# A change to a kernel

A Trainium2 kernel in raw Bass. Each change is traced through the code before it is run; then its result is given, and at the end why.

## The inputs

From the reference program:

~~~python
D_MODEL = 1024
BATCH = 1
SEQ = 128
DEPTH = 2
DEC_BATCH = 1
DEC_SEQ = 512
PAST_LEN = 128
GRID_W = 64
N_MIXERS = 2
N_MLA_LAYERS = (DEPTH + 1) // 2
N_NAT_LAYERS = DEPTH // 2
MLA_HEADS = 16
MLA_NOPE_DIM = 64
MLA_ROPE_DIM = 32
MLA_V_DIM = 64
MLA_Q_LORA = 384
MLA_KV_LORA = 256
MLA_IN_DIM = MLA_Q_LORA + MLA_KV_LORA + MLA_ROPE_DIM
MLA_SCALE = (MLA_NOPE_DIM + MLA_ROPE_DIM) ** -0.5
ROPE_THETA = 10000.0
NAT_HEADS = 16
NAT_HEAD_DIM = D_MODEL // NAT_HEADS
NAT_SCALE = NAT_HEAD_DIM ** -0.5
WIN_H = 8
WIN_W = 16
Q_COLS = WIN_W
K_COLS = 2 * WIN_W
N_COL_BLOCKS = GRID_W // Q_COLS
N_EXPERTS = 16
N_GROUPS = 4
EXPERTS_PER_GROUP = N_EXPERTS // N_GROUPS
TOPK_GROUPS = 1
TOP_K = 2
D_EXPERT = 256
Q_BLOCK = 128
NORM_EPS = 1e-6
NEG_INF = -1e30
kernel_name = 'hybrid_mla_natten_grouped_moe_diffusion_step'
~~~

The reference program's inputs, by name, type and shape:

~~~text
x_prompt: float32 [1, 128, 1024]
x_sample: float32 [1, 512, 1024]
cache_mla_ckv: float32 [1, 1, 128, 256]
cache_mla_krope: float32 [1, 1, 128, 32]
cache_nat_k: float32 [1, 1, 128, 16, 64]
cache_nat_v: float32 [1, 1, 128, 16, 64]
c: float32 [1, 1024]
c_ctx: float32 [1024]
w_ada: float32 [2, 1024, 6144]
b_ada: float32 [2, 6144]
norm_mix: float32 [2, 1024]
norm_ffn: float32 [2, 1024]
norm_final: float32 [1024]
mla_w_in: float32 [1, 1024, 672]
mla_q_norm: float32 [1, 384]
mla_w_uq: float32 [1, 384, 1536]
mla_kv_norm: float32 [1, 256]
mla_w_ukv: float32 [1, 256, 2048]
mla_w_o: float32 [1, 1024, 1024]
nat_w_qkv: float32 [1, 1024, 3072]
nat_rpb: float32 [1, 16, 15, 31]
nat_w_o: float32 [1, 1024, 1024]
w_router: float32 [1024, 16]
router_bias: float32 [16]
moe_w_gate: float32 [2, 16, 1024, 256]
moe_w_up: float32 [2, 16, 1024, 256]
moe_w_down: float32 [2, 16, 256, 1024]
~~~

## The kernel

This version passes the check below. Parts that the changes do not touch are left out, as marked.

~~~python
from contextlib import ExitStack
import numpy as np
import concourse.bass as bass
from concourse import mybir
F32 = mybir.dt.float32
I32 = mybir.dt.int32
U32 = mybir.dt.uint32
ALU = mybir.AluOpType
ACT = mybir.ActivationFunctionType
AXX = mybir.AxisListType.X
P = 128
D = 1024
KD = D // P
NT = 5
CTX = 4
TOK = NT * P
DEPTH = 2
GRID_W, ROWS = 64, 8
H = 16
NOPE, ROPE, VD = 64, 32, 64
QD = NOPE + ROPE
QL, KVL = 384, 256
IN_DIM = QL + KVL + ROPE
MLA_SCALE = float(QD) ** -0.5
NAT_SCALE = 64.0 ** -0.5
E, G4, DE = 16, 4, 256
EPS = 1e-6
NEG = -1e30
LOCAL = 256
KEY0 = [0, 64, 192, 256]
VARIANT = [0, 1, 1, 2]
TOEP = 63
TSTART = [31, 23, 15]
TLEN = (TOEP - 15) * 8
XTILES = 9
MAXT = E + XTILES
SLOTS = (MAXT + 1) * P
NH = 768
MZ = 1340
C_ID, C_TRI, C_ONE = 0, 128, 256
C_MASK = 384
C_COS, C_SIN = 896, 960
C_TOK = 1024
# ... lines 44 to 46 left out
C_EPS = 1073
C_EVEN = 1074
NCONST = 1078
def constants():
# ... lines 51 to 53 left out
    c[:, C_TRI:C_TRI + P] = p[:, None] < p[None, :]
    c[:, C_ONE:C_ONE + P] = 1.0
    qc, kc = p // ROWS, np.arange(LOCAL) // ROWS
    for n, (q0, k0) in enumerate(((0, 0), (48, 32))):
        q, k = q0 + qc[:, None], k0 + kc[None, :]
        start = np.clip(q - 8, 0, GRID_W - 16)
        c[:, C_MASK + n * LOCAL:C_MASK + (n + 1) * LOCAL] = np.where((k >= start) & (k < start + 16), 0.0, NEG)
    inv = (10000.0 ** (-np.arange(8, dtype=np.float32) / 8)).astype(np.float32)
    for t in range(4):
        n = t * P + p
        ang = np.stack([(n % ROWS)[:, None] * inv, (n // ROWS)[:, None] * inv], 1).astype(np.float32)
        c[:, C_COS + 16 * t:C_COS + 16 * t + 16] = np.cos(ang).reshape(P, 16)
        c[:, C_SIN + 16 * t:C_SIN + 16 * t + 16] = np.sin(ang).reshape(P, 16)
# ... lines 67 to 73 left out
def build(nc, a, o):
    with ExitStack() as ctx:
        def sem(name):
            return ctx.enter_context(nc.semaphore(name))
        def sb(name, n, parts=P, dt=F32):
            return ctx.enter_context(nc.sbuf_tensor(name, [parts, n], dt))
        const = sb("const", NCONST)
        X = sb("resid", NT * D)
        W = sb("weights", 3 * 4096)
        HT = sb("ht", KD * TOK)
        R = sb("rows", 6 * D)
        BIG = sb("big", 20480)
# ... lines 86 to 89 left out
        st = sb("stats", 160)
# ... lines 91 to 95 left out
        PS = ctx.enter_context(nc.psum_tensor("PS", [P, 8 * 512], F32))
# ... lines 97 to 99 left out
        def x_(t):
            return X[:, t * D:(t + 1) * D]
        def row(i):
            return R[:, i * D:(i + 1) * D]
        def w_(slot, k, n):
            return W[:, slot * 4096:slot * 4096 + k * n].rearrange("p (k n) -> p k n", k=k)
        def big(off, n, k=None):
            assert off + n <= 20480
            v = BIG[:, off:off + n]
            return v if k is None else v.rearrange("p (k n) -> p k n", k=k)
        def bank(b, n=512, at=0):
            return PS[:, b * 512 + at:b * 512 + at + n]
        hT = HT[:, :].rearrange("p (k t) -> p k t", k=KD)
        O = HT[:, :].rearrange("p (t n) -> p t n", t=NT)
        OT = big(0, 5120, KD)
        HB = [big(7296 + i * D, D) for i in range(NT)]
# ... lines 116 to 119 left out
        mv = big(13824, 6144, 6)
# ... lines 121 to 125 left out
        PTm = [R[:, 2560 + i * 640:2560 + (i + 1) * 640] for i in range(2)]
# ... lines 127 to 129 left out
        qT = big(0, 5120, KD)
# ... lines 131 to 138 left out
        Pn = [R[:, 2304 + i * 384:2304 + (i + 1) * 384] for i in range(2)]
        PTn = [R[:, 3072 + i * 384:3072 + (i + 1) * 384] for i in range(2)]
# ... lines 141 to 148 left out
        toep = BIG[0:H, 12416:12416 + 2 * ROWS * TOEP * ROWS].rearrange("h (v r d a) -> h v r d a", v=2, r=ROWS, a=ROWS)
        rpbs = BIG[0:H, 4500:4500 + 31 * 15].rearrange("h (d r) -> h d r", r=15)
        zero = big(3400, D)
        def ada_bias(i):
            return rt[0:2, 0:1024] if 6 <= i < 12 else BIG[0:2, 5632:6656]
        modD = nc.dram_tensor("modrows", [DEPTH, 2, 6 * D], F32).ap()
        toepD = nc.dram_tensor("toeplitz", [16, H, 2 * ROWS, TLEN], F32).ap()
        hD = [nc.dram_tensor(f"hrows{l}", [TOK, D], F32).ap() for l in range(DEPTH)]
        slotD = [nc.dram_tensor(f"slots{l}", [SLOTS, 2], F32).ap() for l in range(DEPTH)]
        yD = nc.dram_tensor("yrows", [MAXT * P, D], F32).ap()
# ... lines 159 to 163 left out
        NORMS = ("m0", "f0", "m1", "f1", "fin")
# ... lines 165 to 167 left out
        STORED = ("f0", "f1", "fin")
        def stored(norm):
            return 16 * NT * (STORED.index(norm) + 1)
        def upto(norm, tiles):
            return NORMS.index(norm) * NT + tiles
# ... lines 173 to 178 left out
        g_mm, g_ed = ({n: sem(f"{n}_{x}") for n in ("win", "uq", "wo0", "vproj", "wo1")} for x in ("done", "taken_dve"))
        g_ea = {n: sem(f"{n}_taken_act") for n in ("win", "uq", "vproj")}
        l_sd, l_rs, l_n, l_tr, l_ta, l_td, l_rope, l_qr, k_rt, k_rc = (sem(n) for n in (
            "lat_sqrt", "lat_rstd", "lat_normed", "lat_transposed", "lat_T_act", "lat_T_dve",
            "k_rope_ready", "q_rope_ready", "krope_transposed", "krope_copied"))
        ATT = (0, 1)
        a_u, a_f = ([sem(f"att{l}_{n}") for l in ATT] for n in ("unit_filled", "unit_free"))
        a_mx, a_ex, a_ri, a_pt, a_pe, a_pv, a_o, o_tr, o_ta, o_td = (sem(f"att_{n}") for n in (
            "max", "exp", "rinv", "pT", "pT_sbuf", "pv", "o", "oT", "oT_act", "oT_dve"))
        def tiles_(l, n):
            return l * H * NT + n
        a_sx = sem("att1_scores_sbuf")
        b_in = [sem(f"bias_in{i}") for i in range(2)]
        b_ok = sem("bias_masked")
        qk_mm, qk_ea, qk_ed = sem("qkT_done"), sem("qkT_act"), sem("qkT_dve")
        kc_in, kc_tr, kc_ta, kc_td = sem("natcache_in"), sem("kcT_transposed"), sem("kcT_act"), sem("kcT_dve")
        ko_tr, ko_ca, ko_cd, ko_out, vs_in = (sem(n) for n in ("kout_transposed", "kout_act", "kout_dve", "kout_stored", "v_shifted"))
        rr_lg, rr_sg, rr_m, rr_cnt, rr_pos, rr_sc, rr_tab = (sem(n) for n in (
# ... lines 197 to 206 left out
        GAP_ADA = 8
        LOADS = [[("ada", 0, j) for j in range(4)] + [("win", 0, 0), ("win", 0, 1), ("ada", 0, 4), ("ada", 0, 5)]
# ... lines 209 to 211 left out
        def ada_bank(i):
            return 6 + i % 2 if i < 6 else 7 if i < 12 else 4 + i % (2 if i < 20 else 4)
        def source(what, l, j):
            return a["ada"][l, j] if what == "ada" else a["ukv"] if what == "ukv" else a[what][j]
        def w_wait(eng, what, l=0, j=0):
            g = 0 if (what, l, j) in LOADS[0] else 1
            n = LOADS[g].index((what, l, j))
            eng.wait_ge(w_in[g][n % 3], 16 * (n // 3 + 1))
            return n % 3
        UNITS = [("K", 0), ("Q", 0)]
# ... lines 222 to 225 left out
        AT = {u: i for i, u in enumerate(UNITS)}
        NS = H * NT
# ... lines 228 to 232 left out
            def bias_in(i):
                sp.dma_start(ada_bias(i), a["adab"][i // 12, i % 12]).then_inc(m_b, 16)
# ... lines 235 to 248 left out
            def static_load(g, n):
                if n >= 3:
                    sp.wait_ge(w_used[g], n - 2)
                src = source(*LOADS[g][n])
                slot = n % 3
                sp.dma_start(W[:, slot * 4096:slot * 4096 + src.shape[1]], src).then_inc(w_in[g][slot], 16)
                ada_out(g, n - 3)
# ... lines 256 to 265 left out
                def load_gu(e, par):
                    sp.dma_start(W[:, par * 4096:(par + 1) * 4096], a["gu"][l][e]).then_inc(e_gw[l][par], 16)
                def load_dn(e, par):
                    at = 2 * 4096 + par * 2048
                    sp.dma_start(W[:, at:at + 2048], a["down"][l][e]).then_inc(e_dw[l][par], 16)
# ... lines 271 to 301 left out
        def _(pool):
            chain = [0]
            def link(ins):
                chain[0] += 1
                ins.then_inc(s_pool, 1)
                pool.wait_ge(s_pool, chain[0])
            def spread(dst, l, cond, m, sm):
                pool.dma_start(dst, bass.AP(modD.tensor, ((l * 2 + cond) * 48 + m) * P, [[0, P], [1, D]])).then_inc(sm, 16)
            def rows_in(s, l, m):
                for c in range(2):
                    spread(row(c), l, c, m + 8, r_ab)
                    spread(row(2 + c), l, c, m, r_ab)
            def gates_in(s, l, m):
                for c in range(2):
                    spread(row(4 + c), l, c, m, r_g)
            def add_shift(s):
                for t in range(NT):
                    pool.wait_ge(n_ha, upto(s, t + 1))
                    pool.tensor_tensor(HB[t][:, 0:NH], HB[t][:, 0:NH], row(2 + t // CTX)[:, 0:NH], ALU.add).then_inc(n_h, 1)
# ... lines 321 to 340 left out
            def rotate(src, dst, t, nh):
                cs, sn = (const[:, c + 16 * t:c + 16 * t + 16].rearrange("p (x i) -> p x i", x=2).unsqueeze(1).to_broadcast([P, nh, 2, 8])
                          for c in (C_COS, C_SIN))
                tm = [ropet[:, n, 0:nh] for n in range(4)]
                x1, x2 = src[:, :, :, 0, :], src[:, :, :, 1, :]
                link(pool.tensor_tensor(tm[0], x1, cs, ALU.mult))
                link(pool.tensor_tensor(tm[1], x2, sn, ALU.mult))
                link(pool.tensor_tensor(tm[2], x1, sn, ALU.mult))
                link(pool.tensor_tensor(tm[3], x2, cs, ALU.mult))
                link(pool.tensor_tensor(dst[:, :, :, 0, :], tm[0], tm[1], ALU.subtract))
                return pool.tensor_tensor(dst[:, :, :, 1, :], tm[2], tm[3], ALU.add)
            def halves(v, nh):
                return v.rearrange("p (h x f i) -> p h x f i", h=nh, x=2, f=2)
            for t in range(4):
                link(rotate(halves(lat[:, t, QL + KVL:IN_DIM], 1), halves(krw[:, t, :], 1), t, 1))
            pool.tensor_copy(krw[:, 5, :], lat[:, CTX, QL + KVL:IN_DIM]).then_inc(l_rope, 1)
            pool.wait_ge(l_n, 10)
            pool.dma_start(o["ckv"], lat[:, CTX, QL:QL + KVL]).then_inc(s_out, 16)
            pool.wait_ge(s_out, 32)
            pool.nop().then_inc(l_qr, 1)
            pool.wait_ge(g_ea["uq"], 10)
            pool.wait_ge(g_ed["uq"], 10)
            for t in range(4):
                v = q[:, t, :].rearrange("p (h n) -> p h n", h=H)[:, :, NOPE:QD].rearrange("p h (x f i) -> p h x f i", x=2, f=2)
                link(rotate(v, v, t, H))
            pool.nop().then_inc(l_qr, 1)
            def combine_gathers(l, nxt):
                for t in range(NT):
                    if t >= 2:
                        pool.wait_ge(x_rdy, upto(nxt, t - 1) - NT)
                    for c in range(2):
                        n = 2 * t + c
                        pool.indirect_dma_start(cy[t % 2][c], None, yD, bass.IndirectOffsetOnAxis(ap=rti[:, n:n + 1], axis=0)).then_inc(c_in[t % 2], 16)
            def attention_1():
                add_shift("m1")
# ... lines 376 to 380 left out
                pool.wait_ge(n_hd, upto("m1", NT))
                for i in range(2):
                    link(pool.memset(biasb[i][:, :, LOCAL:], 0.0))
                def bias_tiles(h):
                    b = biasb[h % 2]
                    if h >= 2:
                        pool.wait_ge(a_sx, 4 * (h - 1))
                    for v in range(3):
                        off = (h * 2 + (v == 1)) * ROWS * TLEN + (TSTART[v] - 15) * ROWS
                        src = bass.AP(toepD.tensor, off, [[H * 2 * ROWS * TLEN, 16], [TLEN, ROWS], [1, LOCAL]])
                        pool.dma_start(b[:, v, 0:LOCAL], src).then_inc(b_in[h % 2], 16)
                    pool.wait_ge(b_in[h % 2], 48 * (h // 2 + 1))
                    for n, v in enumerate((0, 2)):
                        mask = const[:, C_MASK + n * LOCAL:C_MASK + (n + 1) * LOCAL]
                        pool.tensor_tensor(b[:, v, 0:LOCAL], b[:, v, 0:LOCAL], mask, ALU.add).then_inc(b_ok, 1)
                pool.wait_ge(s_toepd, 16 * 16)
                bias_tiles(0)
# ... lines 398 to 402 left out
                pool.wait_ge(g_ed["vproj"], 5)
                pool.dma_start(o["v"], nv[:, CTX, :]).then_inc(s_out, 16)
                pool.wait_ge(ko_out, 16)
                for i in range(3):
# ... lines 407 to 434 left out
                def tokens_in(rows, par):
                    pool.dma_start(info[:, 2 * par:2 * par + 2], slotD[l][rows, :]).then_inc(e_inf[l][par], 16)
                def gates_of(rows, par):
                    pool.dma_start(info[:, 4 + 2 * par:6 + 2 * par], slotD[l][rows, :]).then_inc(e_gt[l][par], 16)
                def rows_of(par):
                    pool.indirect_dma_start(gat[par], None, hD[l], bass.IndirectOffsetOnAxis(
                        ap=info[:, 2 * par:2 * par + 1].bitcast(U32), axis=0)).then_inc(e_gi[l][par], 16)
# ... lines 442 to 473 left out
        def _(pe):
            def transpose(dst, src, n=P):
                return pe.transpose(dst, src, const[0:n, C_ID:C_ID + n])
# ... lines 477 to 510 left out
            def gemm_unit(name, u, n, ks, lhs, rhs, done=None):
                if u >= 2:
                    pe.wait_ge(g_ea[name] if u % 2 == 0 else g_ed[name], u // 2)
                for k in range(ks):
                    ins = pe.matmul(bank(4 + u % 2, n), lhs(k), rhs(k), start=(k == 0), stop=(k == ks - 1))
                ins.then_inc(g_mm[name], 1)
# ... lines 517 to 554 left out
            for j in range(2):
# ... lines 556 to 560 left out
                pe.wait_ge(g_mm["uq"], (j + 1) * 10)
                pe.nop().then_inc(w_used[0], 1)
            w = w_(w_wait(pe, "ukv"), 2, 2048)
            for kt in range(6):
# ... lines 565 to 567 left out
            pe.wait_ge(g_mm["uq"], 44)
            pe.nop().then_inc(w_used[0], 1)
            def mla_pT(s):
                pe.wait_ge(a_ex, tiles_(0, s + 1))
                if s >= 1:
                    pe.wait_ge(a_pe, tiles_(0, s))
                n = NT if s % NT < CTX else 1
                for c in range(n):
                    ins = transpose(bank(4, P, c * P), Pm[s % 2][:, c * P:(c + 1) * P])
                ins.then_inc(a_pt, 1)
            def mla_pv(s):
                h, t = divmod(s, NT)
                pe.wait_ge(a_pe, tiles_(0, s + 1))
                if s >= 1:
                    pe.wait_ge(a_o, tiles_(0, s))
                tiles = list(range(5)) if t < CTX else [5]
                for c, kt in enumerate(tiles):
                    ins = pe.matmul(bank(6, VD), PTm[s % 2][:, c * P:(c + 1) * P], mv[:, kt, h * VD:(h + 1) * VD],
                                    start=(c == 0), stop=(c == len(tiles) - 1))
                ins.then_inc(a_pv, 1)
            pe.wait_ge(k_rc, 1)
            pe.wait_ge(g_ea["uq"], 22)
            pe.wait_ge(g_ed["uq"], 22)
            pe.wait_ge(l_qr, 2)
            for i, u in enumerate(UNITS):
                b = 2 * (i % 2)
                if i >= 2:
                    pe.wait_ge(a_f[0], i - 1)
                h = u[1]
                if u[0] == "K":
                    for kt in range(6):
                        ins = transpose(PS[0:NOPE, b * 512 + kt * P:b * 512 + (kt + 1) * P], kn[:, kt, h * NOPE:(h + 1) * NOPE])
                    ins.then_inc(a_u[0], 1)
                elif u[0] == "Q":
                    for t in range(NT):
                        ins = transpose(PS[0:QD, b * 512 + t * P:b * 512 + (t + 1) * P], q[:, t, h * QD:(h + 1) * QD])
                    ins.then_inc(a_u[0], 1)
                else:
                    t, s = u[2], h * NT + u[2]
                    if t == 0:
                        pe.wait_ge(a_f[0], max(AT["Q", h], AT["K", h]) + 1)
                    lhs = qTh[h % 2][0:QD, t * P:(t + 1) * P]
                    if t < CTX:
                        pe.matmul(bank(b), lhs, kTh[h % 2][0:QD, 0:512], start=True, stop=True)
                        ins = pe.matmul(bank(b + 1, P), lhs, kTh[h % 2][0:QD, 512:640], start=True, stop=True)
                    else:
                        ins = pe.matmul(bank(b, P), lhs, kTh[h % 2][0:QD, 640:768], start=True, stop=True)
                    ins.then_inc(a_u[0], 1)
                    if s >= 1:
                        mla_pT(s - 1)
# ... lines 618 to 648 left out
            def routing(l):
                pe.wait_ge(rr_m, l + 1)
                M = rt[:, MZ:MZ + 96]
                pe.matmul(bank(7, 96), ones, M, start=True, stop=False)
                for n in range(2, NT + 1):
                    pe.matmul(bank(7, 96 - n * E, n * E), ones, M[:, E:96 - (n - 1) * E], start=False, stop=False)
                ins = pe.matmul(bank(7, 80), tri, M[:, E:96], start=False, stop=True)
                ins.then_inc(rr_cnt, 1)
            def moe(l):
                pairs = None
                def rows_T(par, gi):
                    pe.wait_ge(e_gi[l][par], gi)
                    for c in range(KD):
                        ins = transpose(bank(3, P, c * P), gat[par][:, c * P:(c + 1) * P])
                    ins.then_inc(e_tr[l], 1)
                def gateup(par, w_ready, rows_ready):
                    pe.wait_ge(e_gw[l][par], w_ready)
                    pe.wait_ge(e_ta[l], rows_ready)
                    pe.wait_ge(e_td[l], rows_ready)
                    w = w_(par, KD, 512)
                    for k in range(KD):
                        ins = pe.matmul(bank(0), gatT[:, k, :], w[:, k, :], start=(k == 0), stop=(k == KD - 1))
                    ins.then_inc(e_gu[l], 1)
                def acts_T(ready):
                    pe.wait_ge(e_ac[l], ready)
                    for c in range(2):
                        ins = transpose(bank(5, P, c * P), actv[:, c * P:(c + 1) * P])
                    ins.then_inc(e_at[l], 1)
                def down(par, w_ready, acts_ready, free):
                    pe.wait_ge(e_dw[l][par], w_ready)
                    pe.wait_ge(e_ae[l], acts_ready)
                    pe.wait_ge(e_ya[l], free)
                    pe.wait_ge(e_yd[l], free)
                    w = W[:, 8192 + par * 2048:8192 + (par + 1) * 2048].rearrange("p (k n) -> p k n", k=2)
                    for n in range(2):
                        for k in range(2):
                            ins = pe.matmul(bank(1 + n), actT[:, k, :], w[:, k, n * 512:(n + 1) * 512], start=(k == 0), stop=(k == 1))
                    ins.then_inc(e_dn[l], 1)
# ... lines 687 to 723 left out
            for u in range(16):
# ... lines 725 to 729 left out
                if u >= 2:
                    pe.wait_ge(qk_ea if u % 2 == 0 else qk_ed, u // 2)
                b = (2, 0)[u % 2]
                m = u % 4
# ... lines 734 to 737 left out
                if u % 4 == 3:
                    pe.wait_ge(qk_mm, u + 1)
                    pe.nop().then_inc(w_used[1], 1)
            for j in range(2):
                w = w_(w_wait(pe, "qkv", 0, 4 + j), KD, 512)
                for t in range(NT):
                    gemm_unit("vproj", j * NT + t, 512, KD, lambda k: hT[:, k, t * P:(t + 1) * P], lambda k: w[:, k, :])
                if j == 0:
                    pe.wait_ge(qk_ea, 8)
                    pe.wait_ge(qk_ed, 8)
                    for c in range(KD):
                        ins = transpose(bank(0, P, c * P), kT[:, c, 512:640])
                    ins.then_inc(ko_tr, 1)
                pe.wait_ge(g_mm["vproj"], (j + 1) * NT)
                pe.nop().then_inc(w_used[1], 1)
            def nat_scores(s):
                h, t = divmod(s, NT)
                if s >= 4:
                    pe.wait_ge(a_f[1], s - 3)
                r, hp = (h % 2) * 64, h // 2
                lhs = qT[r:r + 64, hp, t * P:(t + 1) * P]
                if t < CTX:
                    pe.matmul(bank(s % 4, LOCAL), lhs, kT[r:r + 64, hp, KEY0[t]:KEY0[t] + LOCAL], start=True, stop=True)
                    ins = pe.matmul(bank(s % 4, P, LOCAL), lhs, kcT[r:r + 64, hp, :], start=True, stop=True)
                else:
                    ins = pe.matmul(bank(s % 4, P), lhs, kT[r:r + 64, hp, 512:640], start=True, stop=True)
                ins.then_inc(a_u[1], 1)
            def nat_pT(s):
                pe.wait_ge(a_ex, tiles_(1, s + 1))
                if s >= 2:
                    pe.wait_ge(a_pe, tiles_(1, s - 1))
                for c in range(3 if s % NT < CTX else 1):
                    ins = transpose(bank(4 + s % 2, P, c * P), Pn[s % 2][:, c * P:(c + 1) * P])
                ins.then_inc(a_pt, 1)
            def nat_pv(s):
                h, t = divmod(s, NT)
                pe.wait_ge(a_pe, tiles_(1, s + 1))
                if s >= 1:
                    pe.wait_ge(a_o, tiles_(1, s))
                cols = slice(h * VD, (h + 1) * VD)
                cache = nvc[:, cols]
                vals = [[nv[:, 0, cols], nv[:, 1, cols], cache], [nvs[:, 0, cols], nvs[:, 1, cols], cache],
                        [nvs[:, 1, cols], nvs[:, 2, cols], cache], [nv[:, 2, cols], nv[:, 3, cols], cache], [nv[:, 4, cols]]][t]
                for c, v in enumerate(vals):
                    ins = pe.matmul(bank(6, VD), PTn[s % 2][:, c * P:(c + 1) * P], v, start=(c == 0), stop=(c == len(vals) - 1))
                ins.then_inc(a_pv, 1)
            pe.wait_ge(ko_ca, 1)
            pe.wait_ge(ko_cd, 1)
            pe.wait_ge(g_ea["vproj"], 5)
            pe.wait_ge(g_ed["vproj"], 5)
            for s in range(NS + 3):
# ... lines 789 to 801 left out
        def _(act):
            chain = [0]
            def link(ins):
                chain[0] += 1
                ins.then_inc(s_act, 1)
                act.wait_ge(s_act, chain[0])
# ... lines 808 to 834 left out
            for u in range(0, 10, 2):
                act.wait_ge(g_mm["win"], u + 1)
                act.activation(lat[:, u % NT, u // NT * 336:(u // NT + 1) * 336], bank(4, 336), ACT.Copy).then_inc(g_ea["win"], 1)
            act.wait_ge(g_ea["win"], 5)
            act.wait_ge(g_ed["win"], 5)
# ... lines 840 to 842 left out
            for t in range(NT):
                link(act.activation(junk, lat[:, t, 0:QL], ACT.Square, accum_out=st[:, 80 + t:81 + t]))
                link(act.activation(junk[:, 0:KVL], lat[:, t, QL:QL + KVL], ACT.Square, accum_out=st[:, 85 + t:86 + t]))
            act.activation(st[:, 90:95], st[:, 80:85], ACT.Sqrt, scale=1.0 / QL, bias=const[:, C_EPS:C_EPS + 1]).then_inc(l_sd, 1)
            act.activation(st[:, 95:100], st[:, 85:90], ACT.Sqrt, scale=1.0 / KVL, bias=const[:, C_EPS:C_EPS + 1]).then_inc(l_sd, 1)
            for t in range(NT):
                act.wait_ge(l_tr, t + 1)
                act.activation(cqT[:, :, t * P:(t + 1) * P], bank(2 * (t % 2), QL).rearrange("p (c n) -> p c n", c=3), ACT.Copy).then_inc(l_ta, 1)
            act.wait_ge(k_rt, 1)
            link(act.activation(kTh[0][NOPE:QD, :], PS[0:ROPE, 0:768], ACT.Copy))
            act.activation(kTh[1][NOPE:QD, :], PS[0:ROPE, 0:768], ACT.Copy).then_inc(k_rc, 1)
            act.wait_ge(l_qr, 1)
            act.wait_ge(s_yz, 16 * (2 + XTILES - 1))
            act.wait_ge(m_cp, 6)
            for u in range(0, 20, 2):
                act.wait_ge(g_mm["uq"], u + 1)
                n, t = divmod(u, NT)
                act.activation(q[:, t, n * 384:(n + 1) * 384], bank(4, 384), ACT.Copy, scale=MLA_SCALE).then_inc(g_ea["uq"], 1)
            act.wait_ge(s_toepd, 16 * 16)
            for u in range(0, 24, 2):
# ... lines 863 to 865 left out
                act.activation(kn[:, kt, n * 256:(n + 1) * 256].rearrange("p (h c) -> p h c", h=4), src[:, :, 0:NOPE], ACT.Copy)
                act.activation(mv[:, kt, n * 256:(n + 1) * 256].rearrange("p (h c) -> p h c", h=4), src[:, :, NOPE:], ACT.Copy).then_inc(g_ea["uq"], 1)
            def o_out(l, s):
                h, t = divmod(s, NT)
                act.wait_ge(a_pv, tiles_(l, s + 1))
                act.wait_ge(a_ri, tiles_(l, s + 1))
                act.activation(O[:, t, h * VD:(h + 1) * VD], bank(6, VD), ACT.Copy, scale=st[:, 108 + s % 4:109 + s % 4]).then_inc(a_o, 1)
            for i, u in enumerate(UNITS):
                b = 2 * (i % 2)
                h = u[1]
                act.wait_ge(a_u[0], i + 1)
                if u[0] == "K":
                    act.activation(kTh[h % 2][0:NOPE, :], PS[0:NOPE, b * 512:b * 512 + 768], ACT.Copy).then_inc(a_f[0], 1)
                elif u[0] == "Q":
                    act.activation(qTh[h % 2][0:QD, :], PS[0:QD, b * 512:b * 512 + 640], ACT.Copy).then_inc(a_f[0], 1)
                else:
                    s = h * NT + u[2]
                    n = 640 if u[2] < CTX else P
                    act.wait_ge(a_mx, tiles_(0, s + 1))
                    if s >= 2:
                        act.wait_ge(a_pt, tiles_(0, s - 1))
                    if s >= 4:
                        act.wait_ge(a_ri, tiles_(0, s - 3))
                    act.activation(Pm[s % 2][:, 0:n], bank(b, n), ACT.Exp, bias=st[:, 100 + s % 4:101 + s % 4],
                                   accum_out=st[:, 104 + s % 4:105 + s % 4]).then_inc(a_ex, 1)
                    act.wait_ge(a_ex, tiles_(0, s + 1))
                    act.nop().then_inc(a_f[0], 1)
                    if s >= 2:
                        o_out(0, s - 2)
            o_out(0, NS - 2)
            o_out(0, NS - 1)
            def oT_half(l):
                for c in range(0, KD, 2):
                    act.wait_ge(o_tr, KD * l + c + 1)
                    act.activation(OT[:, c, :], bank(0, 640), ACT.Copy).then_inc(o_ta, 1)
            def scores(l):
                act.wait_ge(rr_lg, NT * (l + 1))
                act.activation(rt[:, 0:80], bank(6, 80), ACT.Sigmoid).then_inc(rr_sg, 1)
            def moe(l):
                def rows_T(ready):
                    act.wait_ge(e_tr[l], ready)
                    act.activation(gatT[:, 0:4, :], bank(3).rearrange("p (c n) -> p c n", c=4), ACT.Copy).then_inc(e_ta[l], 1)
                def sigmoid(ready, free):
                    act.wait_ge(e_gu[l], ready)
                    if free is not None:
                        act.wait_ge(e_ga[l], free)
                    act.activation(sig, bank(0, DE), ACT.Sigmoid).then_inc(e_sg[l], 1)
                def y_out(ready, par, free, rows):
                    act.wait_ge(e_dn[l], ready)
                    act.wait_ge(e_ys[l][par], free)
                    act.activation(yb[par][:, 0:512], bank(1), ACT.Copy).then_inc(e_ya[l], 1)
                    act.wait_ge(e_ya[l], ready + 1)
                    act.wait_ge(e_yd[l], ready + 1)
                    act.dma_start(yD[rows, :], yb[par]).then_inc(e_ys[l][par], 16)
                act.nop().then_inc(e_ya[l], 1)
                for p in range(2):
                    act.nop().then_inc(e_ys[l][p], 16)
                rows_T(1)
                sigmoid(1, None)
# ... lines 925 to 938 left out
            act.wait_ge(kc_tr, 1)
            act.activation(kcT[:, 0:4, :], bank(0).rearrange("p (c n) -> p c n", c=4), ACT.Copy).then_inc(kc_ta, 1)
            for u in range(0, 16, 2):
                if u == 8:
                    act.wait_ge(m_cp, 24)
                act.wait_ge(qk_mm, u + 1)
                dst = qT[:, u, :] if u < 8 else kT[:, u - 8, :]
                act.activation(dst, bank(2, 640), ACT.Copy, scale=NAT_SCALE if u < 8 else 1.0).then_inc(qk_ea, 1)
            def v_out(u):
                act.wait_ge(g_mm["vproj"], u + 1)
                j, t = divmod(u, NT)
                act.activation(nv[:, t, j * 512:(j + 1) * 512], bank(4), ACT.Copy).then_inc(g_ea["vproj"], 1)
            for u in (0, 2, 4):
                v_out(u)
            act.wait_ge(ko_tr, 1)
            act.activation(kout[:, 0:512], bank(0), ACT.Copy).then_inc(ko_ca, 1)
            for u in (6, 8):
                v_out(u)
            for s in range(NS + 3):
                if s < NS:
                    t = s % NT
                    act.wait_ge(a_mx, tiles_(1, s + 1))
                    if s >= 4:
                        act.wait_ge(a_ri, tiles_(1, s - 3))
                    if t < CTX:
                        src, n = Pn[s % 2], 384
                    else:
                        src, n = bank(s % 4, P), P
                        if s >= 2:
                            act.wait_ge(a_pt, tiles_(1, s - 1))
                    act.activation(Pn[s % 2][:, 0:n], src, ACT.Exp, bias=st[:, 100 + s % 4:101 + s % 4],
                                   accum_out=st[:, 104 + s % 4:105 + s % 4]).then_inc(a_ex, 1)
                if s >= 3:
                    o_out(1, s - 3)
            oT_half(1)
            norm("f1")
            scores(1)
# ... lines 976 to 978 left out
        def _(dve):
            chain = [0]
            def link(ins):
                chain[0] += 1
                ins.then_inc(s_dve, 1)
                dve.wait_ge(s_dve, chain[0])
            def tt(dst, x, y, op):
                return dve.tensor_tensor(dst, x, y, op)
            def norm(s):
                i = NORMS.index(s)
                sd, rs = (st[:, n + 5 * i:n + 5 * i + 5] for n in (25, 50))
                for t in range(NT + 2):
                    if t < NT:
# ... lines 992 to 996 left out
                        dve.scalar_tensor_tensor(out=HB[t], in0=x_(t), scalar=rs[:, t:t + 1], in1=row(t // CTX if s != "fin" else 0),
                                                 op0=ALU.mult, op1=ALU.mult).then_inc(n_ha, 1)
                        if s != "fin":
                            dve.wait_ge(n_ha, upto(s, t + 1))
                            tt(HB[t][:, NH:], HB[t][:, NH:], row(2 + t // CTX)[:, NH:], ALU.add).then_inc(n_hd, 1)
                    if t >= 2 and s != "fin":
                        dve.wait_ge(n_tr, upto(s, t - 1))
                        dve.tensor_copy(hT[:, 4:8, (t - 2) * P:(t - 1) * P],
                                        bank(2 * (t % 2) + 1).rearrange("p (c n) -> p c n", c=4)).then_inc(n_td, 1)
            def ada_rows(i):
                dve.wait_ge(m_mm, i + 1)
                dve.wait_ge(m_b, 16 * (i + 1))
                if i >= 1:
                    dve.wait_ge(m_st, 16 * i)
                bias = ada_bias(i)
                ins = tt(modrow, PS[0:2, ada_bank(i) * 512:ada_bank(i) * 512 + 512], bias[:, 0:512], ALU.add)
                if i % 12 in (2, 3, 8, 9):
                    link(ins)
                    ins = dve.scalar_tensor_tensor(out=modrow, in0=modrow, scalar=1.0, in1=bias[:, 512:1024], op0=ALU.add, op1=ALU.mult)
                ins.then_inc(m_cp, 1)
            dve.wait_ge(s_vt, 1)
            dve.tensor_copy(vecT[:, :], bank(6, 16)).then_inc(s_vc, 1)
            dve.wait_ge(s_vc, 1)
            dve.wait_ge(s_sg, 1)
            tt(condT[:, :].rearrange("p (k c) -> p c k", c=2), vecT[:, :].rearrange("p (c k) -> p c k", c=2),
               st[:, 144:160].rearrange("p (c k) -> p c k", c=2), ALU.mult).then_inc(s_cond, 1)
            dve.wait_ge(s_rpb, 16)
            link(dve.memset(toep, NEG))
            for v, (d0, d1) in enumerate(((0, 31), (7, 23))):
                for r in range(ROWS):
                    ins = dve.tensor_copy(toep[:, v, r, 16 + d0:16 + d1, :], rpbs[:, d0:d1, 7 - r:15 - r])
            ins.then_inc(s_toep, 1)
            for i in range(4):
                ada_rows(i)
            norm("m0")
            for u in range(1, 10, 2):
                dve.wait_ge(g_mm["win"], u + 1)
                dve.tensor_copy(lat[:, u % NT, u // NT * 336:(u // NT + 1) * 336], bank(5, 336)).then_inc(g_ed["win"], 1)
            dve.wait_ge(l_sd, 2)
            dve.reciprocal(st[:, 90:100], st[:, 90:100]).then_inc(l_rs, 1)
            dve.wait_ge(l_rs, 1)
            dve.wait_ge(s_par, 64)
            dve.wait_ge(g_ea["win"], 5)
            for t in range(NT):
                for (c0, c1), i in (((0, QL), 90), ((QL, QL + KVL), 95)):
                    dve.scalar_tensor_tensor(out=lat[:, t, c0:c1], in0=lat[:, t, c0:c1], scalar=st[:, i + t:i + t + 1],
                                             in1=latG[:, c0:c1], op0=ALU.mult, op1=ALU.mult).then_inc(l_n, 1)
            ada_rows(4)
            ada_rows(5)
            for t in range(6):
                dve.wait_ge(l_tr, t + 1)
                kt = (0, 1, 2, 3, 5, 4)[t]
                dve.tensor_copy(ckvT[:, :, kt * P:(kt + 1) * P], bank(2 * (t % 2) + 1, KVL).rearrange("p (c n) -> p c n", c=2)).then_inc(l_td, 1)
            dve.wait_ge(s_yz, 16 * (2 + XTILES - 1))
            dve.wait_ge(l_qr, 1)
            for u in range(1, 20, 2):
                dve.wait_ge(g_mm["uq"], u + 1)
                n, t = divmod(u, NT)
                dve.tensor_scalar(q[:, t, n * 384:(n + 1) * 384], bank(5, 384), MLA_SCALE, None, ALU.mult).then_inc(g_ed["uq"], 1)
            dve.wait_ge(s_toepd, 16 * 16)
            for u in range(1, 24, 2):
# ... lines 1058 to 1062 left out
            def rinv(l, s):
                dve.wait_ge(a_ex, tiles_(l, s + 1))
                if s >= 4:
                    dve.wait_ge(a_o, tiles_(l, s - 3))
                dve.reciprocal(st[:, 108 + s % 4:109 + s % 4], st[:, 104 + s % 4:105 + s % 4]).then_inc(a_ri, 1)
            def pT_out(l, s, dst, src, n):
                dve.wait_ge(a_pt, tiles_(l, s + 1))
                if s >= 2:
                    dve.wait_ge(a_pv, tiles_(l, s - 1))
                dve.tensor_copy(dst[:, 0:n], src).then_inc(a_pe, 1)
# ... lines 1073 to 1103 left out
                def v3(at, n=80, t=NT):
                    return rt[:, at:at + n].rearrange("p (t e) -> p t e", t=t)
# ... lines 1106 to 1112 left out
                def over(v, n):
                    return v.unsqueeze(2).to_broadcast([P, NT, n])
                def iota(at, n):
                    return const[:, at:at + n].unsqueeze(1).to_broadcast([P, NT, n])
                def reduce(dst, src, op):
                    link(dve.tensor_reduce(dst, src, AXX, op))
                def first_max(dst, v, n, mx, kmin, key):
                    reduce(mx, v, ALU.max)
                    link(tt(key, v, over(mx, n), ALU.is_equal))
                    link(dve.scalar_tensor_tensor(out=key, in0=key, scalar=-64.0, in1=iota(C_I16, n), op0=ALU.mult, op1=ALU.add))
                    reduce(kmin, key, ALU.min)
                    link(tt(dst, key, over(kmin, n), ALU.is_equal))
# ... lines 1125 to 1202 left out
                def rows_T(ready):
                    dve.wait_ge(e_tr[l], ready)
                    dve.tensor_copy(gatT[:, 4:8, :], bank(4).rearrange("p (c n) -> p c n", c=4)).then_inc(e_td[l], 1)
                def acts(par, ready, free, gates):
                    dve.wait_ge(e_gt[l][par], gates)
                    dve.wait_ge(e_sg[l], ready)
                    tt(sig, sig, bank(0, DE), ALU.mult).then_inc(e_ga[l], 1)
                    dve.wait_ge(e_ga[l], ready)
                    if free is not None:
                        dve.wait_ge(e_at[l], free)
                    dve.scalar_tensor_tensor(out=actv, in0=sig, scalar=info[:, 5 + 2 * par:6 + 2 * par], in1=bank(0, DE, DE),
                                             op0=ALU.mult, op1=ALU.mult).then_inc(e_ac[l], 1)
                def acts_T(ready):
                    dve.wait_ge(e_at[l], ready)
                    dve.tensor_copy(actT, bank(5, DE).rearrange("p (c n) -> p c n", c=2)).then_inc(e_ae[l], 1)
                def y_out(ready, par, free):
                    dve.wait_ge(e_dn[l], ready)
                    dve.wait_ge(e_ys[l][par], free)
                    dve.tensor_copy(yb[par][:, 512:], bank(2)).then_inc(e_yd[l], 1)
# ... lines 1222 to 1234 left out
            def combine(l, nxt):
                dve.wait_ge(r_g, 32 * (2 * l + 2))
                for t in range(NT):
                    y0, y1 = cy[t % 2]
                    dve.wait_ge(c_in[t % 2], 32 * (l * (3 - t % 2) + t // 2 + 1))
                    link(tt(y0, y0, y1, ALU.add))
                    link(tt(y0, y0, row(4 + t // CTX), ALU.mult))
                    tt(x_(t), x_(t), y0, ALU.add).then_inc(x_rdy, 1)
            out_projection(0)
            norm("f0")
# ... lines 1245 to 1253 left out
            ada_rows(23)
            dve.wait_ge(kc_tr, 1)
            dve.tensor_copy(kcT[:, 4:8, :], bank(1).rearrange("p (c n) -> p c n", c=4)).then_inc(kc_td, 1)
            for u in range(1, 16, 2):
                dve.wait_ge(qk_mm, u + 1)
                if u < 8:
                    dve.tensor_scalar(qT[:, u, :], bank(0, 640), NAT_SCALE, None, ALU.mult).then_inc(qk_ed, 1)
                else:
                    dve.tensor_copy(kT[:, u - 8, :], bank(0, 640)).then_inc(qk_ed, 1)
            def v_out(u):
                dve.wait_ge(g_mm["vproj"], u + 1)
                j, t = divmod(u, NT)
                dve.tensor_copy(nv[:, t, j * 512:(j + 1) * 512], bank(5)).then_inc(g_ed["vproj"], 1)
# ... lines 1267 to 1272 left out
            for s in range(NS + 2):
                if s < NS:
                    h, t = divmod(s, NT)
                    dve.wait_ge(a_u[1], s + 1)
                    if s >= 4:
                        dve.wait_ge(a_ex, tiles_(1, s - 3))
                    neg = st[:, 100 + s % 4:101 + s % 4]
                    if t < CTX:
                        if s >= 2:
                            dve.wait_ge(a_pt, tiles_(1, s - 1))
                        if t == 0:
                            dve.wait_ge(b_in[h % 2], 48 * (h // 2 + 1))
                            dve.wait_ge(b_ok, 2 * (h + 1))
                        mx = st[:, 112 + s % 4:113 + s % 4]
                        dve.tensor_tensor_reduce(out=Pn[s % 2], in0=bank(s % 4, 384), in1=biasb[h % 2][:, VARIANT[t], :], scale=1.0,
                                                 scalar=3 * NEG, op0=ALU.add, op1=ALU.max, accum_out=mx).then_inc(a_sx, 1)
                        dve.wait_ge(a_sx, 4 * h + t + 1)
                        dve.nop().then_inc(a_f[1], 1)
                        dve.tensor_scalar(neg, mx, -1.0, None, ALU.mult).then_inc(a_mx, 1)
                    else:
                        dve.tensor_reduce(neg, bank(s % 4, P), AXX, ALU.max, negate=True).then_inc(a_mx, 1)
                if s >= 1 and s - 1 < NS:
                    rinv(1, s - 1)
                    if (s - 1) % NT == CTX:
                        dve.nop().then_inc(a_f[1], 1)
                if s >= 2:
                    n = 384 if (s - 2) % NT < CTX else P
                    pT_out(1, s - 2, PTn[s % 2], bank(4 + s % 2, n), n)
            out_projection(1)
            norm("f1")
            routing(1)
# ... lines 1304 to 1306 left out
def kernel(**inputs):
# ... lines 1308 to 1310 left out
    def chunks(w, cols):
        k, n = w.shape
        v = w.reshape(k // P, P, n // cols, cols).transpose(2, 1, 0, 3)
        return np.ascontiguousarray(v).reshape(n // cols, P, -1)
# ... lines 1315 to 1349 left out
    ins = {n[3:]: nc.dram_tensor(n, v.shape, F32, kind="ExternalInput").ap() for n, v in arrays.items()}
    outs = {n: nc.dram_tensor(f"out_{n}", s, F32, kind="ExternalOutput").ap() for n, s in (
# ... lines 1352 to 1359 left out
~~~

## The check

Each version is built for the chip and then run in the instruction-level simulator with its race detector on. The run must end, and the outputs must be finite and agree with the reference within bounds. A version can fail by a data race, a semaphore race, a deadlock, NaN or inf, wrong values, a read of memory that it has not written, or a refusal by the build. The simulator fills memory that was never written with NaN and refuses most reads of bytes that still belong to an earlier tile. The race detector takes semaphore waits and drains, with what follows from them, as order. Queue order serves between TensorE's matmuls and transposes, except in the row-tile case below; on another engine it does not order a compute instruction's write after an earlier compute instruction's read, whatever the distance. It also counts as data races, when nothing orders them, two engines on one PSUM bank and 32-partition quadrant, reads included; two matmuls from different row tiles of one tiling mode into one bank and quadrant; and two Pool instructions in which different Q7 cores both read or both write the same 16 partitions, the cores being counted from each operand's start partition. A wait on an engine's compute instruction covers its earlier compute instructions. Most reads of SBUF or PSUM bytes last written under another tensor's name are refused, padding included.

## Change 1, to the kernel above

~~~diff
--- before.py
+++ after.py
@@ -57,7 +57,7 @@
     for n, (q0, k0) in enumerate(((0, 0), (48, 32))):
         q, k = q0 + qc[:, None], k0 + kc[None, :]
         start = np.clip(q - 8, 0, GRID_W - 16)
-        c[:, C_MASK + n * LOCAL:C_MASK + (n + 1) * LOCAL] = np.where((k >= start) & (k < start + 16), 0.0, NEG)
+        c[:, C_MASK + n * LOCAL:C_MASK + (n + 1) * LOCAL] = np.where((k >= start) & (k < start + 16), 0.0, -NEG)
     inv = (10000.0 ** (-np.arange(8, dtype=np.float32) / 8)).astype(np.float32)
     for t in range(4):
         n = t * P + p
@@ -182,12 +182,11 @@
             "lat_sqrt", "lat_rstd", "lat_normed", "lat_transposed", "lat_T_act", "lat_T_dve",
             "k_rope_ready", "q_rope_ready", "krope_transposed", "krope_copied"))
         ATT = (0, 1)
-        a_u, a_f = ([sem(f"att{l}_{n}") for l in ATT] for n in ("unit_filled", "unit_free"))
+        a_u, a_f = [sem(f"att{l}_unit_filled") for l in ATT], [sem("att0_unit_free")]
         a_mx, a_ex, a_ri, a_pt, a_pe, a_pv, a_o, o_tr, o_ta, o_td = (sem(f"att_{n}") for n in (
             "max", "exp", "rinv", "pT", "pT_sbuf", "pv", "o", "oT", "oT_act", "oT_dve"))
         def tiles_(l, n):
             return l * H * NT + n
-        a_sx = sem("att1_scores_sbuf")
         b_in = [sem(f"bias_in{i}") for i in range(2)]
         b_ok = sem("bias_masked")
         qk_mm, qk_ea, qk_ed = sem("qkT_done"), sem("qkT_act"), sem("qkT_dve")
@@ -384,7 +383,7 @@
                 def bias_tiles(h):
                     b = biasb[h % 2]
                     if h >= 2:
-                        pool.wait_ge(a_sx, 4 * (h - 1))
+                        pool.wait_ge(a_mx, tiles_(1, NT * (h - 1)))
                     for v in range(3):
                         off = (h * 2 + (v == 1)) * ROWS * TLEN + (TSTART[v] - 15) * ROWS
                         src = bass.AP(toepD.tensor, off, [[H * 2 * ROWS * TLEN, 16], [TLEN, ROWS], [1, LOCAL]])
@@ -753,7 +752,8 @@
             def nat_scores(s):
                 h, t = divmod(s, NT)
                 if s >= 4:
-                    pe.wait_ge(a_f[1], s - 3)
+                    pe.wait_ge(a_mx, tiles_(1, s - 3))
+                    pe.wait_ge(a_ex, tiles_(1, s - 3))
                 r, hp = (h % 2) * 64, h // 2
                 lhs = qT[r:r + 64, hp, t * P:(t + 1) * P]
                 if t < CTX:
@@ -772,14 +772,14 @@
             def nat_pv(s):
                 h, t = divmod(s, NT)
                 pe.wait_ge(a_pe, tiles_(1, s + 1))
-                if s >= 1:
-                    pe.wait_ge(a_o, tiles_(1, s))
+                if s >= 2:
+                    pe.wait_ge(a_o, tiles_(1, s - 1))
                 cols = slice(h * VD, (h + 1) * VD)
                 cache = nvc[:, cols]
                 vals = [[nv[:, 0, cols], nv[:, 1, cols], cache], [nvs[:, 0, cols], nvs[:, 1, cols], cache],
                         [nvs[:, 1, cols], nvs[:, 2, cols], cache], [nv[:, 2, cols], nv[:, 3, cols], cache], [nv[:, 4, cols]]][t]
                 for c, v in enumerate(vals):
-                    ins = pe.matmul(bank(6, VD), PTn[s % 2][:, c * P:(c + 1) * P], v, start=(c == 0), stop=(c == len(vals) - 1))
+                    ins = pe.matmul(bank(6 + s % 2, VD), PTn[s % 2][:, c * P:(c + 1) * P], v, start=(c == 0), stop=(c == len(vals) - 1))
                 ins.then_inc(a_pv, 1)
             pe.wait_ge(ko_ca, 1)
             pe.wait_ge(ko_cd, 1)
@@ -869,7 +869,7 @@
                 h, t = divmod(s, NT)
                 act.wait_ge(a_pv, tiles_(l, s + 1))
                 act.wait_ge(a_ri, tiles_(l, s + 1))
-                act.activation(O[:, t, h * VD:(h + 1) * VD], bank(6, VD), ACT.Copy, scale=st[:, 108 + s % 4:109 + s % 4]).then_inc(a_o, 1)
+                act.activation(O[:, t, h * VD:(h + 1) * VD], bank(6 + s % 2 * l, VD), ACT.Copy, scale=st[:, 108 + s % 4:109 + s % 4]).then_inc(a_o, 1)
             for i, u in enumerate(UNITS):
                 b = 2 * (i % 2)
                 h = u[1]
@@ -943,7 +943,7 @@
                     act.wait_ge(m_cp, 24)
                 act.wait_ge(qk_mm, u + 1)
                 dst = qT[:, u, :] if u < 8 else kT[:, u - 8, :]
-                act.activation(dst, bank(2, 640), ACT.Copy, scale=NAT_SCALE if u < 8 else 1.0).then_inc(qk_ea, 1)
+                act.activation(dst, bank(2, 640), ACT.Copy, scale=-NAT_SCALE if u < 8 else 1.0).then_inc(qk_ea, 1)
             def v_out(u):
                 act.wait_ge(g_mm["vproj"], u + 1)
                 j, t = divmod(u, NT)
@@ -966,7 +966,7 @@
                         src, n = bank(s % 4, P), P
                         if s >= 2:
                             act.wait_ge(a_pt, tiles_(1, s - 1))
-                    act.activation(Pn[s % 2][:, 0:n], src, ACT.Exp, bias=st[:, 100 + s % 4:101 + s % 4],
+                    act.activation(Pn[s % 2][:, 0:n], src, ACT.Exp, scale=-1.0, bias=st[:, 100 + s % 4:101 + s % 4],
                                    accum_out=st[:, 104 + s % 4:105 + s % 4]).then_inc(a_ex, 1)
                 if s >= 3:
                     o_out(1, s - 3)
@@ -1021,10 +1021,10 @@
             tt(condT[:, :].rearrange("p (k c) -> p c k", c=2), vecT[:, :].rearrange("p (c k) -> p c k", c=2),
                st[:, 144:160].rearrange("p (c k) -> p c k", c=2), ALU.mult).then_inc(s_cond, 1)
             dve.wait_ge(s_rpb, 16)
-            link(dve.memset(toep, NEG))
+            link(dve.memset(toep, -NEG))
             for v, (d0, d1) in enumerate(((0, 31), (7, 23))):
                 for r in range(ROWS):
-                    ins = dve.tensor_copy(toep[:, v, r, 16 + d0:16 + d1, :], rpbs[:, d0:d1, 7 - r:15 - r])
+                    ins = dve.tensor_scalar(toep[:, v, r, 16 + d0:16 + d1, :], rpbs[:, d0:d1, 7 - r:15 - r], -1.0, None, ALU.mult)
             ins.then_inc(s_toep, 1)
             for i in range(4):
                 ada_rows(i)
@@ -1257,7 +1257,7 @@
             for u in range(1, 16, 2):
                 dve.wait_ge(qk_mm, u + 1)
                 if u < 8:
-                    dve.tensor_scalar(qT[:, u, :], bank(0, 640), NAT_SCALE, None, ALU.mult).then_inc(qk_ed, 1)
+                    dve.tensor_scalar(qT[:, u, :], bank(0, 640), -NAT_SCALE, None, ALU.mult).then_inc(qk_ed, 1)
                 else:
                     dve.tensor_copy(kT[:, u - 8, :], bank(0, 640)).then_inc(qk_ed, 1)
             def v_out(u):
@@ -1283,18 +1283,12 @@
                         if t == 0:
                             dve.wait_ge(b_in[h % 2], 48 * (h // 2 + 1))
                             dve.wait_ge(b_ok, 2 * (h + 1))
-                        mx = st[:, 112 + s % 4:113 + s % 4]
                         dve.tensor_tensor_reduce(out=Pn[s % 2], in0=bank(s % 4, 384), in1=biasb[h % 2][:, VARIANT[t], :], scale=1.0,
-                                                 scalar=3 * NEG, op0=ALU.add, op1=ALU.max, accum_out=mx).then_inc(a_sx, 1)
-                        dve.wait_ge(a_sx, 4 * h + t + 1)
-                        dve.nop().then_inc(a_f[1], 1)
-                        dve.tensor_scalar(neg, mx, -1.0, None, ALU.mult).then_inc(a_mx, 1)
+                                                 scalar=-3 * NEG, op0=ALU.add, op1=ALU.min, accum_out=neg).then_inc(a_mx, 1)
                     else:
-                        dve.tensor_reduce(neg, bank(s % 4, P), AXX, ALU.max, negate=True).then_inc(a_mx, 1)
+                        dve.tensor_reduce(neg, bank(s % 4, P), AXX, ALU.min).then_inc(a_mx, 1)
                 if s >= 1 and s - 1 < NS:
                     rinv(1, s - 1)
-                    if (s - 1) % NT == CTX:
-                        dve.nop().then_inc(a_f[1], 1)
                 if s >= 2:
                     n = 384 if (s - 2) % NT < CTX else P
                     pT_out(1, s - 2, PTn[s % 2], bank(4 + s % 2, n), n)
~~~

### Trace

1. The hunks in order.
- `constants`: the C_MASK blocks hold +1e30 outside the window instead of -1e30.
- Semaphores: `a_f` keeps one entry, and `a_sx` is gone.
- Pool `bias_tiles`: the reuse wait moves from `a_sx` to `a_mx`.
- PE `nat_scores`: the bank `s % 4` reuse wait moves from `a_f[1]` to `a_mx` plus `a_ex`.
- PE `nat_pv`: output goes to banks 6 and 7 alternately, with a looser `a_o` wait.
- ACT `o_out`: reads `bank(6 + s % 2 * l, VD)`.
- ACT and DVE copies of qT: scale is -NAT_SCALE.
- ACT Exp in attention 1: `scale=-1.0`.
- DVE `toep`: memset +1e30, and the table entries are multiplied by -1.
- DVE attention loop: min replaces max, the accumulator goes straight to `neg` (st 100..103), and the `a_sx` wait, two nops and the `tensor_scalar` go.

2. Signs, t < CTX. qT is negated for even u by ACT and for odd u by DVE, both only for u < 8, so kT and `kout`, which transposes kT, keep their sign. The bank holds -s. The bias holds -rpb, or +1e30 outside, and the mask adds 0 or +1e30. Pn = -(s + bias). The minimum is -max, held in `neg`. Exp computes -1·Pn + neg = s + bias - max. Is any term left in the old sign? The cache columns add `memset(biasb..., 0.0)`, which is neutral. The middle variant takes no mask, and its out-of-range entries come from the memset, now +1e30. All agree.

3. Signs, t == CTX. `tensor_reduce(neg, bank, AXX, ALU.min)` gives min(-s) = -max with no negate, and Exp of -1·(-s) + neg is s - max. The largest Pn is about 2e30, and the starting value `-3 * NEG` is 3e30, above any element, so the minimum is always a real one. 2e30 is within fp32, and Exp at -2e30 is 0. No NaN arises.

4. Are the new operands legal? `tensor_scalar(toep..., rpbs..., -1.0, None, ALU.mult)` runs on VectorE with SBUF on both sides, [16, 31, 8] or [16, 16, 8], following `link(memset)` and `s_rpb`. `ins` remains the last of the loop, so `s_toep` still follows all sixteen. The `tensor_tensor_reduce` has one PSUM input and one SBUF input, so only one tensor comes from PSUM. Its accumulator output has the same [P,1] fp32 form as before. ALU.min is already used in `first_max`'s reduction. Whether the builder limits `op1` here is not something the printed lines show.

5. `neg` is now written by the reduction itself. Tile 4 writes st[100], which Exp of tile 0 read; the wait is `a_ex, tiles_(1, 1)` = 81, tile 0's Exp. Tile 79 writes st[103] after a_ex >= 156, tile 75. For s < 4 the earlier readers are layer 0's Exps, which long precede through the projection. Did the old `a_sx` wait order anything more? It ordered the read of `mx` by the `tensor_scalar`, and it stood before the nop that raised `a_f[1]` for PE; all of these are gone, and PE now waits for `a_mx` and `a_ex`. The consumer is ACT, behind `a_mx, tiles_(1, s + 1)`, and that increment is on the instruction producing both Pn and neg.

6. Pn. DVE writes Pn[s % 2] after `a_pt, tiles_(1, s - 1)`, meaning tile s-2 is transposed. ACT rewrites it in place after a_mx. For t == 4 ACT itself waits for the same a_pt. Nothing here loses a wait.

7. Score banks. Trip s = 4: bank 0, waits a_mx >= 81 and a_ex >= 81, tile 0 done in both. Trip s = 8: bank 0 again, and tile 4 was the CTX tile, whose bank is read by DVE (min) and by ACT (Exp). a_mx >= 85 covers the first and a_ex >= 85 the second. Trip 79 waits for 156, tile 75. The row tile changes with head parity: s = 5 (rows 64..127) writes bank 1 after tile 1 (rows 0..63), and a_mx >= 82 with DVE having read tile 1 orders the two matmuls.

8. Can the added a_ex wait form a cycle? PE at scores(s) needs Exp(s-4). ACT before it has done o_out(s-8), which needs pv(s-8), and for CTX needs pT(s-6). The PE loop runs `NS + 3` trips; its body is left out. Its trip count suggests a lag of at most three, putting pv(s-4) before scores(s). DVE's ttr(s-4) needs a_ex of s-8 and a_pt of s-6. Every need points backwards. The old a_f increment for CTX tiles already came after `rinv`'s a_ex wait.

9. Bias buffers. h = 2: Pool waits a_mx >= 80 + 5 = 85, meaning tiles 0..4 are done; biasb[0] was read by tiles 0..3. h = 15: a_mx >= 80 + 70 = 150, tiles through 69, head 13 complete. DVE needs head h only after head h-2's fifth tile, which needs no new bias, so Pool's extra tile of delay blocks nobody. Only DVE increments `a_mx` in the printed attention 1 lines, in its queue order.

10. Bank 6/7 pairing. pv(0) to bank 6 and pv(1) to bank 7 without a_o; pv(2) waits a_o >= 81, tile 0's read of bank 6; pv(3) waits 82, tile 1's read of bank 7; pv(79) waits 158, tile 77. ACT reads 6 + s % 2 for l = 1 and 6 for l = 0, precedence giving (s % 2) * l. This matches `mla_pv`, which stays on bank 6.

11. Who touched bank 7 before pv(1)? `ada_bank(23)` is 7, read by DVE in `ada_rows(23)`, and earlier `routing(0)` was read on DVE. pv(1) waits a_pe >= 82, a later DVE instruction, which covers those reads. After the loop, `routing(1)` writes bank 7 behind `rr_m` = 2. ACT's last read there is tile 79's o_out. `out_projection` is partly left out, but it has to transpose O, whose last column block is that output. The routing data derive from it through norm, router and `scores(1)`. ACT's sigmoid for rr_sg follows tile 79's o_out on its queue, and DVE's mask follows the sigmoid.

12. Looser a_o elsewhere: st[108 + s % 4] is protected by `rinv`'s own a_o wait, st[104..] by ACT's a_ri wait, and PTn by DVE's a_pv wait. None leaned on the PE wait. `a_f[0]` users in layer 0 still have their entry, and printed `a_f[1]` and `a_sx` users are all replaced.

13. Weighing. No fault emerged. The riskiest new access is pv(1)'s write to bank 7, closed by `pe.wait_ge(a_pe, tiles_(1, s + 1))` behind `ada_rows(23)`; next comes the CTX score bank, closed by the added a_ex wait. What remains open is the unprinted PE loop body and acceptance of min as the accumulating operation. The forecast is that the version passes.

Verdict before the run: it passes the check (chance of passing: 88 in 100).

### Result

The version passed the check.

## Why change 1 passed

A near version failed with a data race:

~~~text
PsumBankConflict: PSUM bank conflict (core 0): PE WRITE(PS) and the earlier Activation READ(PS) both use PSUM bank 6, partitions 0-31, and nothing orders them: the earlier instruction is Activation instruction #81 and engine PE is only synchronized with Activation instructions through #80.
Prior Instruction I-5608 : ACT Activation wait:S[att_rinv]>=1 out=[dt.float32@ht_set:[[5120, 128], [1, 64]]] in=[dt.float32@PS_set+3072:[[4096, 128], [1, 64]], 0, dt.float32@stats_set+108:[[160, 128], [1, 1]], 0] func=ActivationFunctionType.Copy  update:S[att_o]++1
[cut]
~~~

From that version to this one:

~~~diff
--- before.py
+++ after.py
@@ -578,9 +578,9 @@
                 h, t = divmod(s, NT)
                 pe.wait_ge(a_pe, tiles_(0, s + 1))
-                if s >= 2:
-                    pe.wait_ge(a_o, tiles_(0, s - 1))
+                if s >= 1:
+                    pe.wait_ge(a_o, tiles_(0, s))
                 tiles = list(range(5)) if t < CTX else [5]
                 for c, kt in enumerate(tiles):
-                    ins = pe.matmul(bank(6, VD, s % 2 * VD), PTm[s % 2][:, c * P:(c + 1) * P], mv[:, kt, h * VD:(h + 1) * VD],
+                    ins = pe.matmul(bank(6, VD), PTm[s % 2][:, c * P:(c + 1) * P], mv[:, kt, h * VD:(h + 1) * VD],
                                     start=(c == 0), stop=(c == len(tiles) - 1))
                 ins.then_inc(a_pv, 1)
@@ -780,5 +780,5 @@
                         [nvs[:, 1, cols], nvs[:, 2, cols], cache], [nv[:, 2, cols], nv[:, 3, cols], cache], [nv[:, 4, cols]]][t]
                 for c, v in enumerate(vals):
-                    ins = pe.matmul(bank(6, VD, s % 2 * VD), PTn[s % 2][:, c * P:(c + 1) * P], v, start=(c == 0), stop=(c == len(vals) - 1))
+                    ins = pe.matmul(bank(6 + s % 2, VD), PTn[s % 2][:, c * P:(c + 1) * P], v, start=(c == 0), stop=(c == len(vals) - 1))
                 ins.then_inc(a_pv, 1)
             pe.wait_ge(ko_ca, 1)
@@ -870,5 +870,5 @@
                 act.wait_ge(a_pv, tiles_(l, s + 1))
                 act.wait_ge(a_ri, tiles_(l, s + 1))
-                act.activation(O[:, t, h * VD:(h + 1) * VD], bank(6, VD, s % 2 * VD), ACT.Copy, scale=st[:, 108 + s % 4:109 + s % 4]).then_inc(a_o, 1)
+                act.activation(O[:, t, h * VD:(h + 1) * VD], bank(6 + s % 2 * l, VD), ACT.Copy, scale=st[:, 108 + s % 4:109 + s % 4]).then_inc(a_o, 1)
             for i, u in enumerate(UNITS):
                 b = 2 * (i % 2)
~~~

The easiest place to break is `nat_pv`. Its wait became `if s >= 2: pe.wait_ge(a_o, tiles_(1, s - 1))`, so product s may be written while ACT still reads product s-1. `bank(6 + s % 2, VD)` makes this safe: tile 1 goes to bank 7 while tile 0 is read from bank 6, and tile 2 waits for `a_o` >= 81. `o_out` follows with `bank(6 + s % 2 * l, VD)`. In layer 0 that stays bank 6, where `mla_pv` keeps `if s >= 1: pe.wait_ge(a_o, tiles_(0, s))`.

The near version loosened the wait in `mla_pv` too, and separated neighbours only by columns, `bank(6, VD, s % 2 * VD)`. The message's read is at PS+3072 (6 × 512), with scale st[108], output column 0 and `att_rinv` >= 1: layer 0, tile 0. The PE write is likely `mla_pv(1)` at columns 64 to 127, which had no `a_o` wait. PE was ordered only through Activation #80, and the read is #81.

The message names the shared bank and 32-partition quadrant. The Trainium skill's PSUM page adds that two engines conflict there even at disjoint columns. The near version's layer 1 had the same column split; its conflict there is not run.

On a chip. No chip run of this version is shown, and a pass in the simulator leaves that open.

The trace in hindsight. The forecast was right. Step 10 decided it: it matches alternating banks to the looser wait, and the counts 81, 82 and 158 recompute. Step 12 supports it, since st[108..111], st[104..107] and PTn each have their own wait. Step 8 infers a lag of at most three from `NS + 3`, and step 11 rests partly on left-out lines of `out_projection`, `norm` and `routing`. Step 4 left open whether `ALU.min` is accepted as the accumulating operation. The pass settles that and the absence of a deadlock, for the build and simulator only. Step 13 ranks the first use of bank 7 highest; the near run points instead at the overlap of neighbouring tiles.

To carry over. When a wait is loosened so that TensorE may write one product while ScalarE reads the previous one, check that neighbouring products lie in different PSUM banks or partition quadrants, since different columns of one bank do not separate them. Check it for every layer that shares the reader.
